# A change to a kernel

A Trainium2 kernel in Tile. Each change is traced through the code before it is run; then its result is given, and at the end why.

## The inputs

From the reference program:

~~~python
D_MODEL = 1024
BATCH = 1
SEQ = 512
DEPTH = 2
POOL_WIDTH = D_MODEL // 4
FOURIER_WIDTH = D_MODEL // 4
ATTN_WIDTH = D_MODEL // 2
POOL_WINDOWS = (2, 4, 8, 16)
N_POOL_GROUPS = len(POOL_WINDOWS)
POOL_GROUP_DIM = POOL_WIDTH // N_POOL_GROUPS
N_FOURIER_GROUPS = 4
FOURIER_GROUP_DIM = FOURIER_WIDTH // N_FOURIER_GROUPS
ATTN_HEADS = 4
ATTN_HEAD_DIM = ATTN_WIDTH // (2 * ATTN_HEADS)
ATTN_V_DIM = 2 * ATTN_HEAD_DIM
Q_BLOCK = 128
D_FF = 2816
IN_COLS = POOL_WIDTH + FOURIER_WIDTH + 3 * ATTN_WIDTH
NORM_EPS = 1e-6
kernel_name = "hybrid_pool_fourier_diffattn_macaron_encoder"
_drawn_inputs = setup_inputs
def setup_inputs(seed: int = 0) -> dict:
    key = jax.random.key(seed)
    ks = jax.random.split(key, 24)
    f32 = jnp.float32
    def nrm(k, shape, fan_in):
        return jax.random.normal(k, shape, f32) * (fan_in ** -0.5)
    def gain(k, shape):
        return 1.0 + 0.05 * jax.random.normal(k, shape, f32)
    return {
        "x": jax.random.normal(ks[0], (BATCH, SEQ, D_MODEL), f32),
        "ffn1_norm": gain(ks[1], (DEPTH, D_MODEL)),
        "ffn1_w_gate": nrm(ks[2], (DEPTH, D_MODEL, D_FF), D_MODEL),
        "ffn1_w_up": nrm(ks[3], (DEPTH, D_MODEL, D_FF), D_MODEL),
        "ffn1_w_down": nrm(ks[4], (DEPTH, D_FF, D_MODEL), D_FF),
        "mix_norm": gain(ks[5], (DEPTH, D_MODEL)),
        "w_in": nrm(ks[6], (DEPTH, D_MODEL, IN_COLS), D_MODEL),
        "pool_w": nrm(ks[7], (DEPTH, N_POOL_GROUPS, POOL_GROUP_DIM, POOL_GROUP_DIM), POOL_GROUP_DIM),
        "pool_scale": gain(ks[8], (DEPTH, POOL_WIDTH)),
        "fourier_w": nrm(ks[9], (DEPTH, FOURIER_WIDTH, FOURIER_WIDTH), FOURIER_WIDTH),
        "lam_q1": 0.1 * jax.random.normal(ks[10], (DEPTH, ATTN_HEAD_DIM), f32),
        "lam_k1": 0.1 * jax.random.normal(ks[11], (DEPTH, ATTN_HEAD_DIM), f32),
        "lam_q2": 0.1 * jax.random.normal(ks[12], (DEPTH, ATTN_HEAD_DIM), f32),
        "lam_k2": 0.1 * jax.random.normal(ks[13], (DEPTH, ATTN_HEAD_DIM), f32),
        "attn_head_norm": gain(ks[14], (DEPTH, ATTN_WIDTH)),
        "w_out": nrm(ks[15], (DEPTH, D_MODEL, D_MODEL), D_MODEL),
        "ffn2_norm": gain(ks[16], (DEPTH, D_MODEL)),
        "ffn2_w_gate": nrm(ks[17], (DEPTH, D_MODEL, D_FF), D_MODEL),
        "ffn2_w_up": nrm(ks[18], (DEPTH, D_MODEL, D_FF), D_MODEL),
        "ffn2_w_down": nrm(ks[19], (DEPTH, D_FF, D_MODEL), D_FF),
        "final_norm": gain(ks[20], (D_MODEL,)),
    }
def setup_inputs(seed=0):
    import zlib
    import numpy as np
    out = dict(_drawn_inputs(seed))
    spreads = {}
    factors = {'lam_k1': 2.683}
    for name, (base, spread) in spreads.items():
        noise = np.random.default_rng([zlib.crc32(name.encode()), seed]).standard_normal(out[name].shape)
        drawn = base * np.exp(spread * noise) if base else spread * noise
        out[name] = __import__('jax').numpy.asarray(drawn.astype(out[name].dtype))
    for name, factor in factors.items():
        out[name] = (out[name] * factor).astype(out[name].dtype)
    return out
~~~

## The kernel

This version passes the check below.

~~~python
import math
import numpy as np
import concourse.bass as bass
from concourse import mybir
from concourse.masks import make_identity
F32 = mybir.dt.float32
F32R = mybir.dt.float32r
I32 = mybir.dt.int32
AF = mybir.ActivationFunctionType
ALU = mybir.AluOpType
PSUM = bass.MemoryType.PSUM
ADD, SUB, MUL, MAX = ALU.add, ALU.subtract, ALU.mult, ALU.max
P = 128
D = 1024
S = 512
L = 2
DFF = 2816
NF = DFF // P
KT = D // P
NK = KT // 2
NPAIR = NF // 2
CHUNKS = ((0, 4), (4, 8), (8, 11))
TH = S // 2
AHEAD = 3
RAWS = 5
NH = 4
EPS = 1e-6
POOL_WINDOWS = (2, 4, 8, 16)
SLOPES = [2.0 ** (-8.0 * (h + 1) / NH) for h in range(NH)]
NT = S // 2 + 2
NG = 54
NWARM = 8
ORDER = (
    "P0 N L P1 E1 P2 E0 S01 S11 S13 E2 V0 S03 S00 S10 S12 S22 S02 S21 T0 V1 GD VE TD T1 X0 S23 S20 Y0 P3 "
    "T2 PD X1 E3 Y1 A GH S30 S32 AE0 AE1 F PL0 X2 S31 S33 PL1 FE0 T3 W0a FE1 Y2 FG0 W1a FG1 TB X3 FD1 FD0 "
    "Y3 W0b W1b W2 W3"
).split()
C_FFN1, C_MIX, C_FFN2, C_FIN = 0, 16, 32, 48
C_PS, C_HN, C_IC, NSMALL = 56, 60, 68, 100
ON_VECTOR = set("AE0 AE1 FE0 FE1 M0 M1 M2 M3 P1 P2 R3 S01 S02 S21 S31 S33 V1 W3 X0 X3 Y2 Y3".split())
ON_SCALAR = set("S01 S03 S10 S11 S12 S20 S30 S32 S33".split())
def build(tc, xt, gu, dn, qk, wv, wfa, wo, pw, fw, small, lamv, alibi, dft_c, dft_s, out):
    nc = tc.nc
    V, A, G, T = nc.vector, nc.scalar, nc.gpsimd, nc.tensor
    with (
        tc.tile_pool(name="const", bufs=1) as cp,
        tc.tile_pool(name="stage", bufs=7) as stp,
        tc.tile_pool(name="whi", bufs=4) as whp,
        tc.tile_pool(name="wlo", bufs=4) as wlp,
        tc.tile_pool(name="act", bufs=4) as atp,
        tc.tile_pool(name="gen", bufs=NG) as gp,
        tc.tile_pool(name="col", bufs=1) as colp,
        tc.tile_pool(name="psum", bufs=8, space=PSUM) as pp,
    ):
        cnt = [0]
        def g(dt=F32, w=S, name="g"):
            cnt[0] += 1
            return gp.tile([P, w], dt, tag="g", name=f"{name}_{cnt[0]}")
        def col(w, name, bufs):
            cnt[0] += 1
            return colp.tile([P, w], F32, tag=name, bufs=bufs, name=f"{name}_{cnt[0]}")
        def bank(name):
            cnt[0] += 1
            return pp.tile([P, S], F32, tag="b", name=f"{name}_{cnt[0]}")
        def wide(name):
            cnt[0] += 1
            return atp.tile([P, 1024], F32, tag="t", name=f"{name}_{cnt[0]}")
        def f(t):
            return t.bitcast(F32)
        def split(src, hi, lo, lo_eng=None):
            A.activation(hi, src, AF.Copy)
            (lo_eng or V).tensor_tensor(lo, src, f(hi), SUB)
        def mm3(o, lh, ll, rh, rl, start, stop):
            T.matmul(o, lh, rh, start=start, stop=False)
            T.matmul(o, lh, rl, start=False, stop=False)
            T.matmul(o, ll, rh, start=False, stop=stop)
        raws, recipes = [], []
        def raw(src, w=1024, plus=None):
            raws.append((src, w, plus))
            return len(raws) - 1
        def operand_of(t, w=1024, eng=V, then=None):
            recipes.append((t, w, eng, then))
        for l in range(L):
            for n in range(2):
                i = 2 * l + n
                if n:
                    src = {f"P{h}": qk[l, h] for h in range(NH)}
                    src |= {"V0": wv[l, 0], "V1": wv[l, 1], "A": wfa[l, 1], "F": wfa[l, 0]}
                    src |= {"W0a": wo[l, 0], "W1a": wo[l, 1], "W2": wo[l, 2], "W3": wo[l, 3]}
                    for x in ORDER:
                        if x in src:
                            for z in range(2):
                                operand_of(raw(src[x][:, z * 1024 : (z + 1) * 1024]), eng=V if x in ON_VECTOR else None)
                for c0, c1 in CHUNKS:
                    tail = []
                    for u in range(c0, c1):
                        a11, a21, a22, a12 = [gu[i, u][:, q * 1024 : (q + 1) * 1024] for q in range(4)]
                        if not raws:
                            for x in (a11, a12, a21, a22):
                                operand_of(raw(x))
                            continue
                        t, t11 = raw(a21, plus=a22), raw(a11)
                        t12, t22 = raw(a12), raw(a22)
                        if u == 1 and i == 0:
                            for x, then in ((t11, a21), (t, a11), (t11, None), (t, a12), (t12, None)):
                                operand_of(x, then=then)
                            tail = [(t22, None), (t, None)]
                            continue
                        for x, then in [(t, a11), (t11, a21)] + tail + [(t, a12), (t11, None), (t12, None)]:
                            operand_of(x, then=then)
                        tail = [(t22, None), (t, None)]
                    for x, then in tail:
                        operand_of(x, then=then)
                    for m in range(KT):
                        w = 2 * (c1 - c0) * P
                        operand_of(raw(dn[i, m][:, 2 * c0 * P : 2 * c1 * P], w), w)
        tiles, ready = {}, {}
        pos = [0, 0, 0]
        def load(upto, parts=1):
            while pos[1] < min(len(raws), upto):
                src, w, plus = raws[pos[1]]
                st = stp.tile([P, 1024], F32, tag="st", name=f"st{pos[1]}")
                q = w // parts
                for j in range(parts):
                    nc.sync.dma_start(st[:, j * q : (j + 1) * q], src[:, j * q : (j + 1) * q])
                if plus is not None:
                    G.dma_start(st[:, 0:w], plus, accum_op=ADD)
                tiles[pos[1]] = st
                pos[1] += 1
        def produce(i, parts=1, between=None):
            src, w, eng, then = recipes[i]
            load(src + RAWS)
            t = tiles[src]
            hi = whp.tile([P, 1024], F32R, tag="hi", name=f"hi{i}")
            lo = wlp.tile([P, 1024], F32R, tag="lo", name=f"lo{i}")
            q = w // parts
            for j in range(parts):
                s = slice(j * q, (j + 1) * q)
                if eng is not None:
                    split(t[:, s], hi[:, s], lo[:, s], eng)
                    if between:
                        between(j)
                    continue
                A.activation(hi[:, s], t[:, s], AF.Copy)
                A.activation(lo[:, s], f(hi[:, s]), AF.Copy, scale=-1.0)
                G.dma_start(lo[:, s], t[:, s], accum_op=ADD)
            if then is not None:
                G.dma_start(t[:, 0:w], then, accum_op=ADD)
            ready[i] = hi, lo
        def upto(n):
            while pos[2] < min(len(recipes), n):
                produce(pos[2])
                pos[2] += 1
        def operand(ahead=True):
            i = pos[0]
            pos[0] += 1
            if ahead:
                upto(i + AHEAD + 1)
            return ready.pop(i)
        def weights():
            return (*operand(), *operand())
        sm = cp.tile([P, NSMALL], F32, name="sm")
        nc.sync.dma_start(sm, small)
        X = [cp.tile([P, S], F32, name=f"x{k}") for k in range(KT)]
        load(1, NK)
        for c in range(2):
            for k in range(0, KT, 2):
                (nc.sync if c else nc.scalar).dma_start(X[k][:, c * TH : (c + 1) * TH], xt[k][:, c * TH : (c + 1) * TH])
        load(2)
        for k in range(1, KT, 2):
            nc.sync.dma_start(X[k], xt[k])
        load(RAWS)
        al = cp.tile([P, 896], F32, name="al")
        ident = cp.tile([P, P], F32, name="ident")
        make_identity(nc, ident)
        ones = cp.tile([P, P], F32R, name="ones")
        onef = cp.tile([P, P], F32, name="onef")
        V.memset(onef, 1.0)
        V.tensor_copy(ones, onef)
        warm = g(w=1, name="warm")
        A.activation(warm, onef[:, 0:1], AF.Silu)
        idle0, idle = g(), g(F32R)
        V.memset(idle0, 0.0)
        V.tensor_copy(idle, idle0)
        wb = bank("idle")
        for n in range(NWARM):
            T.matmul(wb, ones, idle, start=n == 0, stop=n == NWARM - 1)
        zf = [cp.tile([P, P], F32, name=f"zf{i}") for i in range(2)]
        for z in zf:
            G.memset(z, 0.0)
        C5 = 1.5 ** 0.2
        D0 = C5 ** (1.0 / 3.0)
        GUESS = 519526879.0 + round(math.log2(D0) * 2.0 ** 23)
        def rsqrt(ss, n, act):
            v = g(name="v")
            if act:
                A.activation(v, ss, AF.Copy, bias=-0.5 * EPS, scale=-0.5 / n)
            else:
                V.tensor_scalar(v, ss, -0.5 / n, -0.5 * EPS, MUL, ADD)
            return rsqrt_of(v, act)
        def rsqrt_of(v, act, w=S):
            y, t = (g(name="y"), g(name="t")) if w == S else (col(w, "ny", 3), col(w, "nt", 2))
            def square():
                if act:
                    A.activation(t, y, AF.Square)
                else:
                    V.tensor_tensor(t, y, y, MUL)
            V.tensor_scalar(y.bitcast(I32), v.bitcast(I32), -0.5, GUESS, MUL, ADD)
            square()
            V.tensor_tensor(t, t, v, MUL)
            V.scalar_tensor_tensor(y, t, 1.5 * D0 * D0, y, ADD, MUL)
            square()
            V.tensor_tensor(t, t, v, MUL)
            V.scalar_tensor_tensor(t, t, 2.5 / C5**3, t, ADD, MUL)
            V.scalar_tensor_tensor(y, t, 1.875 / C5, y, ADD, MUL)
            return y
        def total(hi, lo):
            b = bank("ss")
            T.matmul(b, ones, hi, start=True, stop=False)
            T.matmul(b, ones, lo, start=False, stop=True)
            return b
        one = cp.tile([P, 1], F32, name="one")
        V.memset(one, 1.0)
        def columns(sq):
            b = bank("ss")
            for i in range(4):
                T.matmul(b[:, i : i + 1], sq[:, i * P : (i + 1) * P], one, start=True, stop=True)
            return b[:, 0:4]
        def spread(y):
            r, dg = bank("r"), g(name="dg")
            for i in range(4):
                V.tensor_scalar(dg[:, i * P : (i + 1) * P], ident, y[:, i : i + 1], None, MUL)
            T.matmul(r, onef, dg, start=True, stop=True)
            return r
        class Norm:
            def __init__(self, c):
                self.c, self.h, self.l, self.acc, self.col, self.r = c, {}, {}, None, None, None
            def feed(self, k):
                self.scaled(k)
                self.squared(k)
            def scaled(self, k):
                gain = sm[:, self.c + k : self.c + k + 1]
                self.h[k], self.l[k] = g(F32R, name="xh"), g(F32R, name="xl")
                V.tensor_scalar(self.h[k], X[k], gain, None, MUL)
                V.scalar_tensor_tensor(self.l[k], X[k], gain, f(self.h[k]), MUL, SUB)
            def square(self, k):
                sq = g(name="sq")
                A.activation(sq, X[k], AF.Square)
                return sq
            def add(self, sq):
                if self.acc is None:
                    self.acc = sq
                else:
                    V.tensor_tensor(self.acc, self.acc, sq, ADD)
            def squared(self, k):
                self.add(self.square(k))
            def factor(self):
                v = col(4, "nv", 2)
                V.tensor_scalar(v, columns(self.acc), -0.5 / D, -0.5 * EPS, MUL, ADD)
                self.col = rsqrt_of(v, False, 4)
            def spread(self):
                self.r = g(name="r")
                A.activation(self.r, spread(self.col), AF.Copy)
            def end(self):
                if self.r is None:
                    if self.col is None:
                        self.factor()
                    self.spread()
        class PairNorm(Norm):
            def __init__(self, c):
                super().__init__(c)
                self.b, self.x = {}, {}
            def scaled(self, k):
                gain = sm[:, self.c + k : self.c + k + 1]
                self.b[k] = g(name="xg")
                A.activation(self.b[k], X[k], AF.Copy, scale=gain)
                if k % 2 == 0:
                    return
                b1, b2 = self.b.pop(k - 1), self.b.pop(k)
                self.x[k // 2] = self.joined(b1, b2)
            def joined(self, b1, b2, res=None):
                c0, c1 = slice(0, TH), slice(TH, S)
                ta, tb = g(name="ta"), g(name="tb")
                V.tensor_tensor(ta[:, c0], b1[:, c0], b1[:, c1], SUB)
                V.tensor_tensor(ta[:, c1], b1[:, c1], b2[:, c1], SUB)
                V.tensor_tensor(tb[:, c0], ta[:, c1], b1[:, c0], SUB)
                V.tensor_tensor(tb[:, c1], b2[:, c0], tb[:, c0], ADD)
                src = [(ta, (5, 7)), (tb, (6, 4))]
                if res is None:
                    one = g(F32R, name="xo")
                    split(b1[:, c0], one[:, c0], one[:, c1])
                    res = {1: (one[:, c0], one[:, c1])}
                    src.append((b2, (2, 3)))
                for src, js in src:
                    hi, lo = g(F32R, name="xh"), g(F32R, name="xl")
                    split(src, hi, lo)
                    for j, c in zip(js, (c0, c1)):
                        res[j] = hi[:, c], lo[:, c]
                return res
            def plain(self, k, c):
                gain = sm[:, self.c + k : self.c + k + 1]
                s, c0, c1 = slice(c * TH, (c + 1) * TH), slice(0, TH), slice(TH, S)
                o = g(F32R, name="xo")
                A.activation(o[:, c0], X[k][:, s], AF.Copy, scale=gain)
                V.scalar_tensor_tensor(o[:, c1], X[k][:, s], gain, f(o[:, c0]), MUL, SUB)
                self.x.setdefault(k // 2, {})[1 - c] = o[:, c0], o[:, c1]
            def second(self, k):
                gain = sm[:, self.c + k : self.c + k + 1]
                hi, lo = g(F32R, name="xh"), g(F32R, name="xl")
                A.activation(hi, X[k], AF.Copy, scale=gain)
                V.scalar_tensor_tensor(lo, X[k], gain, f(hi), MUL, SUB)
                for c in range(2):
                    s = slice(c * TH, (c + 1) * TH)
                    self.x[k // 2][2 + c] = hi[:, s], lo[:, s]
            def sums(self, p):
                b = [g(name="xg") for _ in range(2)]
                for z in range(2):
                    k = 2 * p + z
                    A.activation(b[z], X[k], AF.Copy, scale=sm[:, self.c + k : self.c + k + 1])
                self.joined(*b, self.x[p])
        class Final:
            def __init__(self):
                self.acc, self.xg = None, {}
            def feed(self, k):
                sq = g(name="sq")
                A.activation(sq, X[k], AF.Square)
                gain = sm[:, C_FIN + k : C_FIN + k + 1]
                self.xg[k] = g(name="xg")
                A.activation(self.xg[k], X[k], AF.Copy, scale=gain)
                if self.acc is None:
                    self.acc = sq
                elif k < KT - 1:
                    G.tensor_tensor(self.acc, self.acc, sq, ADD)
                else:
                    self.last = sq
            def finish(self):
                v = col(4, "nv", 2)
                V.tensor_scalar(v, columns(self.acc), -0.5 / D, -0.5 * EPS, MUL, ADD)
                V.scalar_tensor_tensor(v, columns(self.last), -0.5 / D, v, MUL, ADD)
                r = spread(rsqrt_of(v, False, 4))
                for k in range(KT):
                    t = g(name="out")
                    V.tensor_tensor(t, r, self.xg[k], MUL)
                    (nc.sync if k % 2 else nc.scalar).dma_start(out[k], t)
        def pair(b, w, rh, rl, ks=range(KT), steps=((0, 4), (4, 7), (7, 8)), between=None):
            w0h, w0l, w1h, w1l = w
            order = [(k, z) for q in steps for z in range(2) for k in range(*q) if k in ks]
            for n, (k, z) in enumerate(order):
                if between and n == 8:
                    between()
                wh, wl = (w0h, w0l) if k < 4 else (w1h, w1l)
                s = slice((2 * (k % 4) + z) * P, (2 * (k % 4) + z + 1) * P)
                mm3(b[z], wh[:, s], wl[:, s], rh[k], rl[k], k == 0, k == KT - 1)
        def halves(x):
            return x.rearrange("p (z n) -> p z n", z=2)
        class Unit:
            def __init__(self, nm):
                self.nm = nm
            def product(self, q, j, start, stop, w=None, ahead=True):
                wh, wl = w or operand(ahead)
                k = {"skip_group_check": True}
                for p in range(NK):
                    xh, xl = self.nm.x[p][j]
                    for z in range(2):
                        s = slice((2 * p + z) * P, (2 * p + z + 1) * P)
                        o = q[:, z * TH : (z + 1) * TH]
                        T.matmul(o, wh[:, s], xh, start=start and p == 0 and z == 0, stop=False, **k)
                        T.matmul(o, wl[:, s], xh, start=False, stop=False, **k)
                        T.matmul(o, wh[:, s], xl, start=False, stop=stop and p == NK - 1 and z == 1, **k)
            def head(self):
                self.qe, self.qa = bank("qe"), bank("qa")
                self.product(self.qe, 5, True, True)
                self.product(self.qa, 1, True, True)
                self.q1 = g(name="q1")
                A.activation(self.q1, self.qa, AF.Copy)
            def middle(self):
                self.qb, self.qg = bank("qb"), bank("qg")
                self.product(self.qb, 6, True, True)
                self.product(self.qg, 7, True, True)
                self.combine()
            def combine(self, then=None, ahead=True):
                self.y, self.v, self.w22 = g(name="y"), g(name="v"), g(name="w22")
                V.tensor_tensor(self.y, self.qb, self.q1, ADD)
                V.tensor_tensor(self.v, self.qe, self.y, ADD)
                V.tensor_tensor(self.w22, self.qg, self.v, SUB)
                self.product(self.qa, 2, False, True, ahead=ahead)
                self.nm.end()
                if then:
                    then()
                r = self.nm.r
                self.r = [r[:, i * TH : (i + 1) * TH].unsqueeze(1).to_broadcast([P, 2, TH]) for i in range(2)]
                self.t = [halves(wide("t")) for _ in range(2)]
                V.tensor_tensor(self.t[0][:, :, 0:TH], halves(self.qa), self.r[0], MUL)
                V.tensor_tensor(self.t[1][:, :, TH:S], halves(self.w22), self.r[1], MUL)
            def tail(self):
                self.product(self.qg, 4, False, True)
                w21, w12 = g(name="w21"), g(name="w12")
                V.tensor_tensor(w21, self.qg, self.y, SUB)
                V.tensor_tensor(self.t[1][:, :, 0:TH], halves(w21), self.r[0], MUL)
                a1 = self.hidden(self.t[1])
                self.product(self.qe, 3, False, True)
                V.tensor_tensor(w12, self.qe, self.y, ADD)
                V.tensor_tensor(self.t[0][:, :, TH:S], halves(w12), self.r[1], MUL)
                return [self.hidden(self.t[0]), a1]
            def hidden(self, t):
                A.activation(t[:, 0], t[:, 0], AF.Silu)
                V.tensor_tensor(t[:, 0], t[:, 0], t[:, 1], MUL)
                h, lo = g(F32R, name="ah"), g(F32R, name="al")
                split(t[:, 0], h, lo)
                return h, lo
        class FirstUnit(Unit):
            def head(self):
                c = [bank("qc") for _ in range(2)]
                for js, n in (((1, 0), True), ((2, 3), False)):
                    w = operand(False)
                    for q, j in zip(c, js):
                        self.product(q, j, n, not n, w)
                return c
            def tail(self, c):
                res = []
                for q in c:
                    t = halves(wide("t"))
                    for i in range(2):
                        s = slice(i * TH, (i + 1) * TH)
                        r = self.nm.r[:, s].unsqueeze(1).to_broadcast([P, 2, TH])
                        V.tensor_tensor(t[:, :, s], halves(q[i]), r, MUL)
                    res.append(self.hidden(t))
                return res
        def begin(nm, act):
            with tc.manual_schedule():
                produce(0, NK, lambda j: nm.plain(2 * j, 0))
                for k in range(0, KT, 2):
                    nm.plain(k, 1)
                produce(1)
                for k in range(1, KT, 2):
                    nm.second(k)
                pos[2] = 2
                upto(4)
                one, two = FirstUnit(nm), Unit(nm)
                c0, c1 = one.head(), one.head()
                for x in nm.x.values():
                    del x[0]
                nm.sums(0)
                for i in range(2):
                    q, c0[i] = c0[i], g(name="c")
                    A.activation(c0[i], q, AF.Copy)
                nm.sums(1)
                upto(5)
                nm.sums(2)
                upto(6)
                nm.sums(3)
                two.qa, two.qe, two.qg, two.qb = bank("qa"), bank("qe"), bank("qg"), bank("qb")
                two.product(two.qa, 1, True, True, ahead=False)
                two.product(two.qe, 5, True, True, ahead=False)
                sq = [nm.square(k) for k in range(KT)]
                two.q1 = g(name="q1")
                A.activation(two.q1, two.qa, AF.Copy)
                upto(7)
                two.product(two.qg, 7, True, True, ahead=False)
                for x in sq:
                    nm.add(x)
                upto(8)
                nm.factor()
                two.product(two.qb, 6, True, True, ahead=False)
                upto(9)
                two.combine(lambda: upto(10), ahead=False)
                upto(11)
                act += one.tail([c0, c1])
            return two
        def ffn(nm, nxt, first=False):
            for c0, c1 in CHUNKS:
                act, last = [], None
                for u in range(c0, c1):
                    if first and u == 0:
                        first, last = None, begin(nm, act)
                        continue
                    if first is None and u == 1:
                        continue
                    unit = Unit(nm)
                    unit.head()
                    if last:
                        act += last.tail()
                    unit.middle()
                    last = unit
                act += last.tail()
                n = 2 * (c1 - c0)
                for m in range(KT):
                    wh, wl = operand()
                    b = bank("dn")
                    for j in range(n):
                        s = slice(j * P, (j + 1) * P)
                        mm3(b, wh[:, s], wl[:, s], *act[j], j == 0, j == n - 1)
                    V.scalar_tensor_tensor(X[m], b, 0.5, X[m], MUL, ADD)
                    if c1 == NPAIR:
                        nxt.feed(m)
        def mixer(l, nm, nxt):
            lam0 = 0.8 - 0.6 * math.exp(-0.3 * l)
            yh, yl = {}, {}
            Y_POOL, Y_HEAD, Y_FOUR = (0, 1), (2, 3, 4, 7), (5, 6)
            def emit_y(i, src, eng=None):
                yh[i], yl[i] = g(F32R, name="yh"), g(F32R, name="yl")
                split(src, yh[i], yl[i], eng)
            def proj(between=None):
                w = weights()
                b = [bank("pp0"), bank("pp1")]
                pair(b, w, nm.h, nm.l, between=between)
                return b
            def qk_parts(h, b):
                tq, tk = g(name="tq"), g(name="tk")
                V.scalar_tensor_tensor(tq, b[0], 0.125 / SLOPES[h], nm.r, MUL, MUL)
                V.tensor_tensor(tk, b[1], nm.r, MUL)
                res = []
                for j in range(2):
                    a, o = slice(64 * j, 64 * j + 64), slice(64 - 64 * j, 128 - 64 * j)
                    qs, kh, kl = g(F32R, name="qs"), g(F32R, name="kh"), g(F32R, name="kl")
                    A.activation(qs[a], tq[a], AF.Copy)
                    A.activation(kh[a], tk[a], AF.Copy)
                    V.tensor_tensor(qs[o], tq[a], f(qs)[a], SUB)
                    V.tensor_tensor(kl[a], tk[a], f(kh)[a], SUB)
                    A.activation(kh[o], tk[a], AF.Copy)
                    A.activation(kl[o], f(kl)[a], AF.Copy)
                    res.append((qs, kh, kl))
                return res
            def scores(h, qt, res):
                u = 384 - P * qt
                mx, nb, rs, rc = col(2, "mx", 4), col(2, "nb", 4), col(2, "rs", 4), col(3, "rc", 4)
                sc = []
                for j in range(2):
                    qs, kh, kl = res[j]
                    b = bank(f"S{h}")
                    T.matmul(b, qs[:, qt * P : (qt + 1) * P], kh, start=True, stop=False)
                    T.matmul(b, qs[:, qt * P : (qt + 1) * P], kl, start=False, stop=True)
                    t = g(name="sc")
                    V.tensor_tensor_reduce(
                        out=t, in0=b, in1=al[:, u : u + S], scale=1.0, scalar=-3.0e38,
                        op0=ADD, op1=MAX, accum_out=mx[:, j : j + 1],
                    )
                    (V if f"M{h}" in ON_VECTOR else G).tensor_scalar(nb[:, j : j + 1], mx[:, j : j + 1], -SLOPES[h], None, MUL)
                    A.activation(t, t, AF.Exp, bias=nb[:, j : j + 1], scale=SLOPES[h], accum_out=rs[:, j : j + 1])
                    sc.append(t)
                V.reciprocal(rc[:, 0:2], rs)
                V.tensor_scalar(rc[:, 2:3], rc[:, 1:2], lm["neg"], None, MUL)
                if f"S{h}{qt}" in ON_SCALAR:
                    A.activation(sc[0], sc[0], AF.Copy, scale=rc[:, 0:1])
                elif f"S{h}{qt}" in ON_VECTOR:
                    V.tensor_scalar(sc[0], sc[0], rc[:, 0:1], None, MUL)
                else:
                    G.tensor_scalar(sc[0], sc[0], rc[:, 0:1], 1.0, MUL, MUL)
                V.scalar_tensor_tensor(sc[0], sc[1], rc[:, 2:3], sc[0], MUL, ADD)
                return sc[0]
            def transposed(h, attn):
                th, tl = [], []
                for kt in range(4):
                    b = bank(f"T{h}")
                    for qt in range(4):
                        T.transpose(b[:, qt * P : (qt + 1) * P], attn[qt][:, kt * P : (kt + 1) * P], ident)
                    hi, lo = g(F32R, name="th"), g(F32R, name="tl")
                    split(b, hi, lo)
                    th.append(hi)
                    tl.append(lo)
                return th, tl
            def weighted(h, tr):
                th, tl = tr
                o = bank(f"AV{h}")
                s = slice(h * P, (h + 1) * P)
                for kt in range(4):
                    mm3(o, vh[kt][:, s], vl[kt][:, s], th[kt], tl[kt], kt == 0, kt == 3)
                sq, hi, lo = g(name="osq"), g(F32R, name="osh"), g(F32R, name="osl")
                A.activation(sq, o, AF.Square)
                split(sq, hi, lo, V if f"X{h}" in ON_VECTOR else G)
                return o, hi, lo
            def head_out(h, o, hi, lo):
                r = rsqrt(total(hi, lo), P, f"R{h}" not in ON_VECTOR)
                t = g(name="yo")
                V.scalar_tensor_tensor(t, o, lm["hn"][:, h : h + 1], r, MUL, MUL)
                emit_y(Y_HEAD[h], t, V if f"Y{h}" in ON_VECTOR else G)
            bk, qkp, attn, tr, av = {}, {}, {h: {} for h in range(NH)}, {}, {}
            lm, vh, vl, pm, four = {}, [], [], {}, {}
            def do_lam():
                lv = g(w=256, name="lv")
                nc.scalar.dma_start(lv, lamv[l])
                lp = g(w=64, name="lp")
                le = col(4, "le", 2)
                for j in range(2):
                    V.tensor_tensor(lp, lv[:, j * 128 : j * 128 + 64], lv[:, j * 128 + 64 : j * 128 + 128], MUL)
                    V.tensor_reduce(le[:, j : j + 1], lp, mybir.AxisListType.X, ADD)
                A.activation(le[:, 0:2], le[:, 0:2], AF.Exp)
                V.tensor_tensor(le[:, 2:3], le[:, 1:2], le[:, 0:1], SUB)
                V.tensor_scalar(le[:, 3:4], le[:, 2:3], -lam0, None, ADD)
                lm["neg"] = le[:, 3:4]
                lm["hn"] = col(4, "hn", 2)
                V.tensor_scalar(lm["hn"], sm[:, C_HN + 4 * l : C_HN + 4 * l + 4], 1.0 - lam0, None, MUL)
            def do_values(c):
                if c == 0:
                    bk["v"] = [bank("v") for _ in range(4)]
                w = weights()
                for kk in range(4):
                    wh, wl = w[2 * (kk // 2)], w[2 * (kk // 2) + 1]
                    s = slice((kk % 2) * S, (kk % 2 + 1) * S)
                    k = 4 * c + kk
                    for tt in range(4):
                        ts = slice(tt * P, (tt + 1) * P)
                        mm3(bk["v"][tt], nm.h[k][:, ts], nm.l[k][:, ts], wh[:, s], wl[:, s], k == 0, k == KT - 1)
            def do_values_out():
                rcol = nm.col
                for tt in range(4):
                    hi, lo = g(F32R, name="vh"), g(F32R, name="vl")
                    A.activation(hi, bk["v"][tt], AF.Copy, scale=rcol[:, tt : tt + 1])
                    V.scalar_tensor_tensor(lo, bk["v"][tt], rcol[:, tt : tt + 1], f(hi), MUL, SUB)
                    vh.append(hi)
                    vl.append(lo)
            def do_pool_loads():
                pwt = g(w=256, name="pw")
                nc.scalar.dma_start(pwt, pw[l])
                four["pw"] = g(F32R, w=256), g(F32R, w=256)
                split(pwt, *four["pw"])
            def do_windows(i):
                e_ = V if f"AE{i}" in ON_VECTOR else G
                W = S + 16
                a = wide("pad")
                G.memset(a[:, 0:8], 0.0)
                G.memset(a[:, S + 8 : W], 0.0)
                V.tensor_tensor(a[:, 8 : S + 8], bk["A"][i], nm.r, MUL)
                m = g(name="m")
                sums, cur = [], a
                for n in range(2 if i == 0 else 4):
                    lo_, hi_ = ((1, 0), (1, 1), (2, 2), (4, 4))[n]
                    nw = wide("win")
                    c0, c1 = ((1, W), (2, W - 1), (4, W - 3), (8, W - 8))[n]
                    e_.tensor_tensor(nw[:, c0:c1], cur[:, c0 - lo_ : c1 - lo_], cur[:, c0 + hi_ : c1 + hi_], ADD)
                    sums.append(nw)
                    cur = nw
                for n, rows in ((-2, slice(0, 64)), (-1, slice(64, 128))):
                    w = sums[n][rows, 8 : S + 8]
                    V.scalar_tensor_tensor(
                        m[rows], w, 1.0 / POOL_WINDOWS[2 * i + 2 + n], a[rows, 8 : S + 8], MUL, SUB)
                    for n, c in enumerate((slice(0, 8), slice(S - 8, S))):
                        ic = sm[rows, C_IC + 16 * i + 8 * n : C_IC + 16 * i + 8 * n + 8]
                        V.tensor_tensor(m[rows, c], w[:, c], ic, MUL)
                for c in (slice(0, 8), slice(S - 8, S)):
                    V.tensor_tensor(m[:, c], m[:, c], a[:, c.start + 8 : c.stop + 8], SUB)
                pm[i] = m
            def do_pool(i):
                pwh, pwl = four["pw"]
                mh, ml = g(F32R), g(F32R)
                split(pm[i], mh, ml)
                o = bank("PL")
                s = slice(i * P, (i + 1) * P)
                mm3(o, pwh[:, s], pwl[:, s], mh, ml, True, True)
                t = g(name="yp")
                c = C_PS + 2 * l + i
                V.tensor_scalar(t, o, sm[:, c : c + 1], None, MUL)
                emit_y(Y_POOL[i], t)
            def do_fold(i):
                ft, e = g(name="ft"), g(name="e")
                V.tensor_tensor(ft, bk["F"][i], nm.r, MUL)
                (V if f"FE{i}" in ON_VECTOR else G).tensor_tensor(e[:, 1:256], ft[:, 1:256], ft[:, 511:256:-1], ADD)
                V.tensor_tensor(e[:, 257:512], ft[:, 1:256], ft[:, 511:256:-1], SUB)
                V.tensor_copy(e[:, 0:1], ft[:, 0:1])
                V.memset(e[:, 256:257], 0.0)
                V.tensor_copy(zf[i][:, 0:1], ft[:, 256:257])
                eh, el = g(F32R, name="eh"), g(F32R, name="el")
                split(e, eh, el)
                zh, zl = g(F32R, w=P, name="zh"), g(F32R, w=P, name="zl")
                split(zf[i], zh, zl)
                four["e", i] = (eh, el)
                four["z", i] = (zh, zl)
            def do_map_loads():
                four["raw"] = g(name="fw"), g(w=256, name="cs")
                nc.scalar.dma_start(four["raw"][0], fw[l])
                nc.scalar.dma_start(four["raw"][1], dft_c)
            def do_channel_maps():
                fwt, cs = four["raw"]
                fwh, fwl, ch, cl = g(F32R), g(F32R), g(F32R, w=256), g(F32R, w=256)
                split(fwt, fwh, fwl)
                split(cs, ch, cl)
                four["gm"] = []
                for z in range(2):
                    b = bank("GH")
                    zs = slice(z * P, (z + 1) * P)
                    for i in range(2):
                        s = slice(i * 256, (i + 1) * 256)
                        mm3(b[:, s], ch[:, zs], cl[:, zs], fwh[:, s], fwl[:, s], True, True)
                    hi, lo = g(F32R), g(F32R)
                    split(b, hi, lo)
                    four["gm"].append((hi, lo))
            def do_table_loads():
                four["rt"] = [g(w=NT, name="tab") for _ in range(5)]
                for j, t in enumerate(four["rt"]):
                    nc.scalar.dma_start(t, dft_s[:, j * NT : (j + 1) * NT])
            def do_tables():
                four["tab"] = []
                for t in four["rt"]:
                    hi, lo = g(F32R, w=NT), g(F32R, w=NT)
                    split(t, hi, lo)
                    four["tab"].append((hi, lo))
            def do_channels(st):
                b = bank("FG")
                for z in range(2):
                    part = []
                    for i in range(2):
                        s = slice(z * 256 + st * P, z * 256 + (st + 1) * P)
                        eh, el = four["e", i]
                        part.append((eh[:, s], el[:, s], z, i))
                    if z and st == 0:
                        part += [(*four["z", i], 0, i) for i in range(2)]
                    for n, (lh, ll, zz, i) in enumerate(part):
                        s = slice(i * 256, (i + 1) * 256)
                        gh, gl = four["gm"][zz]
                        mm3(b[:, z * 256 : (z + 1) * 256], lh, ll, gh[:, s], gl[:, s], n == 0, n == len(part) - 1)
                hi, lo = g(F32R), g(F32R)
                split(b, hi, lo)
                four["fg", st] = (hi, lo)
            def do_positions(ct):
                fg, tabs = [four["fg", 0], four["fg", 1]], four["tab"]
                bp, bq = bank("FP"), bank("FQ")
                for z, b in ((0, bp), (1, bq)):
                    s = slice(z * 256 + ct * P, z * 256 + (ct + 1) * P)
                    for st in range(2):
                        rh, rl = tabs[2 * z + st]
                        mm3(b[:, 0:NT], fg[st][0][:, s], fg[st][1][:, s], rh, rl, st == 0, z == 1 and st == 1)
                s = slice(256 + ct * P, 256 + (ct + 1) * P)
                T.matmul(bp[:, 0:NT], fg[0][0][:, s], tabs[4][0], start=False, stop=False)
                T.matmul(bp[:, 0:NT], fg[0][1][:, s], tabs[4][0], start=False, stop=True)
                pf, t = g(w=NT, name="pf"), g(name="yf")
                A.activation(pf, bp[:, 0:NT], AF.Copy)
                V.tensor_tensor(t[:, 0:257], pf[:, 0:257], bq[:, 0:257], ADD)
                V.tensor_tensor(t[:, 511:256:-1], pf[:, 1:256], bq[:, 1:256], SUB)
                emit_y(Y_FOUR[ct], t)
            def do_out(c, ks=range(KT)):
                if ("w", c) not in bk:
                    bk["w", c] = weights()
                    bk["o", c] = [bank("wo0"), bank("wo1")]
                pair(bk["o", c], bk["w", c], yh, yl, ks)
                if ks[-1] < KT - 1:
                    return
                for z in range(2):
                    m = 2 * c + z
                    V.tensor_tensor(X[m], X[m], bk["o", c][z], ADD)
                    nxt.feed(m)
            steps = {
                "N": nm.factor, "L": do_lam, "V0": lambda: do_values(0), "V1": lambda: do_values(1), "VE": do_values_out,
                "PD": do_pool_loads, "GD": do_map_loads, "GH": do_channel_maps, "TD": do_table_loads, "TB": do_tables,
                "W0a": lambda: do_out(0, range(4)), "W1a": lambda: do_out(1, range(4)),
                "W0b": lambda: do_out(0, range(4, KT)), "W1b": lambda: do_out(1, range(4, KT)),
                "W2": lambda: do_out(2), "W3": lambda: do_out(3),
            }
            for n in ("P0", "P1", "P2", "P3", "A", "F"):
                steps[n] = lambda n=n: bk.__setitem__(n, proj(nm.spread if n == "P1" else None))
            for n, fn in (("AE", do_windows), ("PL", do_pool), ("FE", do_fold), ("FG", do_channels), ("FD", do_positions)):
                for i in range(2):
                    steps[f"{n}{i}"] = lambda fn=fn, i=i: fn(i)
            for h in range(NH):
                steps[f"E{h}"] = lambda h=h: qkp.__setitem__(h, qk_parts(h, bk[f"P{h}"]))
                for qt in range(4):
                    steps[f"S{h}{qt}"] = lambda h=h, qt=qt: attn[h].__setitem__(qt, scores(h, qt, qkp[h]))
                steps[f"T{h}"] = lambda h=h: tr.__setitem__(h, transposed(h, attn[h]))
                steps[f"X{h}"] = lambda h=h: av.__setitem__(h, weighted(h, tr[h]))
                steps[f"Y{h}"] = lambda h=h: head_out(h, *av[h])
            for n in ORDER:
                steps[n]()
        nm = PairNorm(C_FFN1)
        for l in range(L):
            nx = Norm(C_MIX + 8 * l)
            ffn(nm, nx, l == 0)
            if l == 0:
                nc.sync.dma_start(al, alibi)
            nm, nx = nx, PairNorm(C_FFN2 + 8 * l)
            mixer(l, nm, nx)
            nm, nx = nx, PairNorm(C_FFN1 + 8 * (l + 1)) if l + 1 < L else Final()
            ffn(nm, nx)
            nm = nx
        nm.finish()
def _tables():
    p, u = np.arange(P)[:, None], np.arange(896)[None, :]
    alibi = -np.abs(p - u + 384).astype(np.float32)
    inv = np.zeros((2, P, S), np.float32)
    t = np.arange(S)
    for gidx, w in enumerate(POOL_WINDOWS):
        left = w // 2
        c = np.minimum(t + w - left, S) - np.maximum(t - left, 0)
        inv[gidx // 2, 64 * (gidx % 2) : 64 * (gidx % 2) + 64] = (1.0 / c).astype(np.float32)
    norm = 1.0 / math.sqrt(S * 64)
    e = np.outer(np.arange(64), np.arange(64)) % 64
    ang = 2.0 * np.pi * e / 64
    dc = np.zeros((P, 2, P))
    for i in range(2):
        q = slice(64 * i, 64 * i + 64)
        dc[q, 0, q] = np.cos(ang) * norm
        dc[q, 1, q] = -np.sin(ang) * norm
    ts = np.outer(np.arange(S // 2), np.arange(NT)) % S
    cs, sn = np.cos(2 * np.pi * ts / S), np.sin(2 * np.pi * ts / S)
    cs[(4 * ts) % S == 0] = np.round(cs[(4 * ts) % S == 0])
    sn[(4 * ts) % S == 0] = np.round(sn[(4 * ts) % S == 0])
    alt = np.zeros((P, NT))
    alt[0] = (-1.0) ** np.arange(NT)
    ds = np.concatenate([cs[:P], cs[P:], sn[:P], sn[P:], alt], axis=1)
    return alibi, inv, dc.reshape(P, 2 * P).astype(np.float32), ds.astype(np.float32)
def _pack(inputs):
    a = {k: np.asarray(v) for k, v in inputs.items()}
    c = np.ascontiguousarray
    res = {"xt": c(a["x"][0].T).reshape(KT, P, S)}
    gu = np.empty((2 * L, NPAIR, P, 4, NK, 2, P), np.float32)
    dn = np.empty((2 * L, KT, P, NF, P), np.float32)
    for l in range(L):
        for n in range(2):
            i = 2 * l + n
            for z, nm in enumerate(("gate", "up")):
                w = a[f"ffn{n + 1}_w_{nm}"][l].reshape(NK, 2, P, NPAIR, 2, P)
                for q, (row, c_) in enumerate(((0, 0), (1, 0), (1, 1), (0, 1))):
                    gu[i, :, :, q, :, z] = w[:, c_, :, :, row].transpose(2, 1, 0, 3)
            w = a[f"ffn{n + 1}_w_down"][l].reshape(NF, P, KT, P)
            dn[i] = w.transpose(2, 1, 0, 3)
    res["gu"] = gu.reshape(2 * L, NPAIR, P, 4096)
    res["dn"] = dn.reshape(2 * L, KT, P, NF * P)
    win = a["w_in"].reshape(L, KT, P, 2048)
    q = win[..., 512:1024].reshape(L, KT, P, NH, P)
    k = win[..., 1024:1536].reshape(L, KT, P, NH, P)
    res["qk"] = c(np.stack([q, k], axis=4).transpose(0, 3, 2, 1, 4, 5)).reshape(L, NH, P, 2048)
    res["wv"] = c(win[..., 1536:].reshape(L, 2, 4, P, 512).transpose(0, 1, 3, 2, 4)).reshape(L, 2, P, 2048)
    fa = np.stack([win[..., 256:512], win[..., 0:256]], axis=1)
    res["wfa"] = c(fa.transpose(0, 1, 3, 2, 4)).reshape(L, 2, P, 2048)
    wo = a["w_out"].reshape(L, KT, P, 4, 2, P)[:, [0, 1, 4, 5, 6, 2, 3, 7]]
    res["wo"] = c(wo.transpose(0, 3, 2, 1, 4, 5)).reshape(L, 4, P, 2048)
    pw = np.zeros((L, P, 2, P), np.float32)
    for gidx in range(4):
        q = slice(64 * (gidx % 2), 64 * (gidx % 2) + 64)
        pw[:, q, gidx // 2, q] = a["pool_w"][:, gidx]
    res["pw"] = pw.reshape(L, P, 2 * P)
    res["fw"] = c(a["fourier_w"].reshape(L, 2, P, 256).transpose(0, 2, 1, 3)).reshape(L, P, 512)
    sm = np.empty((P, NSMALL), np.float32)
    for nm, o in (("ffn1_norm", C_FFN1), ("mix_norm", C_MIX), ("ffn2_norm", C_FFN2)):
        sm[:, o : o + 16] = a[nm].reshape(2 * KT, P).T
    sm[:, C_FIN : C_FIN + 8] = a["final_norm"].reshape(KT, P).T
    sm[:, C_PS : C_PS + 4] = a["pool_scale"].reshape(4, P).T
    sm[:, C_HN : C_HN + 8] = a["attn_head_norm"].reshape(8, P).T
    lam = np.concatenate([a[f"lam_{n}"] for n in ("q1", "k1", "q2", "k2")], axis=1)
    res["lamv"] = c(np.broadcast_to(lam[:, None], (L, P, 256)))
    res["alibi"], inv, res["dft_c"], res["dft_s"] = _tables()
    for i in range(2):
        sm[:, C_IC + 16 * i : C_IC + 16 * i + 8] = inv[i][:, :8]
        sm[:, C_IC + 16 * i + 8 : C_IC + 16 * i + 16] = inv[i][:, S - 8 :]
    res["small"] = sm
    return res
def kernel(**inputs):
    import concourse.bacc as _bacc
    import concourse.tile as _tile
    from concourse.bass_utils import run_bass_kernel_spmd as _run
    nc = _bacc.Bacc("TRN2", target_bir_lowering=False, num_devices=1)
    arrays, args = {}, {}
    for name, a in _pack(inputs).items():
        arrays[f"in_{name}"] = a
        args[name] = nc.dram_tensor(f"in_{name}", a.shape, F32, kind="ExternalInput").ap()
    args["out"] = nc.dram_tensor("out_t", (KT, P, S), F32, kind="ExternalOutput").ap()
    with _tile.TileContext(nc) as tc:
        build(tc, **args)
    r = _run(nc, [arrays], core_ids=[0])
    return np.ascontiguousarray(r.results[0]["out_t"].reshape(D, S).T).reshape(1, S, D)
~~~

## The check

Each version is built for the chip and then run in the instruction-level simulator with its race detector on. The run must end, and the outputs must be finite and agree with the reference within bounds. A version can fail by a data race, a semaphore race, a deadlock, NaN or inf, wrong values, a read of memory that it has not written, or a refusal by the build. The simulator fills memory that was never written with NaN and refuses most reads of bytes that still belong to an earlier tile. Tile gives a tile its slot at its first write; tiles of one tag take their slots in the order in which the code first writes them, while other ready work may be reordered; a deadlock over slots is found when the kernel is built.

## Change 1, to the kernel above

~~~diff
--- before.py
+++ after.py
@@ -31,9 +31,9 @@
 NG = 54
 NWARM = 8
 ORDER = (
-    "P0 N L P1 E1 P2 E0 S01 S11 S13 E2 V0 S03 S00 S10 S12 S22 S02 S21 T0 V1 GD VE TD T1 X0 S23 S20 Y0 P3 "
-    "T2 PD X1 E3 Y1 A GH S30 S32 AE0 AE1 F PL0 X2 S31 S33 PL1 FE0 T3 W0a FE1 Y2 FG0 W1a FG1 TB X3 FD1 FD0 "
-    "Y3 W0b W1b W2 W3"
+    "P0 N L P1 E1 P2 E0 S01 S11 S13 E2 V0 S03 S00 S10 S12 S22 S02 S21 T0 V1 GD VE T1 X0 S23 S20 Y0 P3 "
+    "T2 PD X1 E3 Y1 A GH S30 S32 AE0 AE1 TD F PL0 X2 S31 S33 PL1 FE0 T3 W0a FE1 Y2 FG0 W1a FG1 TB X3 "
+    "FD1 FD0 Y3 W0b W1b W2 W3"
 ).split()
 C_FFN1, C_MIX, C_FFN2, C_FIN = 0, 16, 32, 48
 C_PS, C_HN, C_IC, NSMALL = 56, 60, 68, 100
~~~

### Trace

1. The diff has one hunk, the `ORDER` string. Token `TD` leaves the place between `VE` and `T1` and returns between `AE1` and `F`; the lines are re-wrapped. `TD` runs `do_table_loads`: five tiles `g(w=NT, name="tab")`, tag `g` with `NG = 54` slots, filled by `nc.scalar.dma_start`. No shape, PSUM bank or semaphore is written differently.

2. Is a token lost or glued by the wrap? The literals end in `P3 ` and `X3 `, both with a trailing space, and the last begins with `FD1`. Every old token appears once, so `split()` returns the same set. That closes on the strings.

3. Does the weight stream shift? The recipe loop tests `if x in src`, whose keys are P0..P3, V0, V1, A, F, W0a, W1a, W2, W3. `TD` is not one, and their mutual order stays. `operand()` therefore pops the same entries for each projection.

4. Who writes the table bytes before a read? `four["rt"]` is created in `do_table_loads`; its only reader is `do_tables`, step `TB`, which follows `FG1`, well after the new `TD`. Each DMA fills all NT = 258 columns of its tile from `dft_s[:, j*258:(j+1)*258]`, and `split(t, hi, lo)` reads the same 258. Five slices cover 1290 columns, exactly the concatenation of four 258-wide tables and `alt`. Both layers run the same list.

5. Can the slots of `g` deadlock? From `VE` to `AE1` the five tabs are now absent, so demand falls by five there. Count what lives when code reaches new `TD`: nm.h and nm.l 16, nm.r 1, vh/vl 8, head-3 parts 6, attn[3] 2 (S30, S32), tr[2] 8, y of heads 0 and 1 4, pm 2, pool weights 2, gm 4. That is 53. Five tabs make 58, above 54.

6. The old order also exceeds 54: entering `GH` it holds 16+1+8+6+8+4+2 = 45 plus 5 tabs, and four split tiles bring 54 before any gm tile. It is a passing version, so program-order life is not the whole rule: independent ready work may run ahead of a blocked first write. There the A banks are emptied into `wide("pad")`, not `g`, which lets F's matmuls take banks.

7. Does the same escape exist for the new block? After `AE1` one tab fits, and the second waits for a release. `F` is `proj`, which writes two PSUM banks and no `g` tile. The eight bank slots are clear for it: A's two are emptied by AE0/AE1, GH's two by split, S30's and S32's two each by the score reduction, all earlier in code and all with slots found: 53 at the height of GH (45+4+4), 52 in S32, 53 after AE1. F's matmuls end the last reads of nm.h and nm.l, freeing 16 slots, more than the four tabs lacking.

8. Could F itself wait on the blocked DMA, which sits on the scalar queue? Its operands need ScalarE copies, `A.activation(hi...)`. By step `A`'s second `operand()`, which calls `upto(i + 4)`, three recipes beyond it are produced, both of F's among them. Those copies do not depend on `TD`, and independent ready work may run ahead of a blocked first write, so a DMA waiting for a slot does not stand before them. Their low halves finish by gpsimd accumulate DMAs, off that queue. No cycle forms.

9. After F, 37 tiles plus 5 tabs, 42, remain, the same set as in the old order at that point; later steps see no greater demand.

10. Are the late DMAs ordered with the slot's former readers and with `TB`? The Trainium skill's DMA page states that only a completed semaphore shows that data landed, not queue order. The Tile context generates those waits from the tile accesses, and the reads in `TB` are ordinary tile reads of the DMA destinations. The later start only shortens time for hiding latency.

11. Forecast: no value, shape or operand changes. The riskiest new access is the second tab DMA meeting a full `g` pool; F's matmuls, needing only banks and weights already produced, release 16 slots and close it. A pass is expected, with a small remainder for the slot scheduler.

Verdict before the run: it passes the check (chance of passing: 86 in 100).

### Result

The version passed the check. It also gave the right result on a Trainium2 chip.

## Why change 1 passed

A near version deadlocked:

~~~text
DeadlockException: Deadlock detected!
Tile t_517_4794 (needed by I-4796, InstActivation from kernel.py::206) is waiting for a slot of tag 'g' of pool 'gen' (bufs=54); all of that tag's slots are held by g_482_4665, g_483_4666, g_508_4746, g_509_4747, g_510_4748, g_511_4749, kh_499_4710, kh_502_4719, kl_500_4711, kl_503_4720, qs_498_4709, qs_501_4718, r_300_3902, tab_435_4467, tab_436_4468, tab_437_4469, tab_438_4470, tab_439_4471, th_485_4674, th_488_4683, th_491_4692, th_494_4701, tl_486_4675, tl_489_4684, tl_492_4693, tl_495_4702, v_515_4791, vh_427_4451, vh_429_4455, vh_431_4459, vh_433_4463, vl_428_4452, vl_430_4456, vl_432_44 [cut]
[cut]
~~~

From that version to this one (the hunks that bear on the fault; 3 others are left out):

~~~diff
--- before.py
+++ after.py
@@ -31,10 +31,9 @@
 NG = 54
 NWARM = 8
-ORDER = "P0 N L P1 E1 P2 E0 S01 S11 S13 E2 V0 S03 S00 S10 S12 S22 S02 S21 T0 V1 GD VE TD".split()
-NAMED = (
-    "S23 S20 T1 X0 P3 PD T2 E3 X1 GS A AE0 AE1 S33 F FE0 T3 FE1 PL0 FG0 PL1 FG1 TB X3 W0a FD0 Y3 FD1 W1a "
-    "W0b W1b W2 W3"
+ORDER = (
+    "P0 N L P1 E1 P2 E0 S01 S11 S13 E2 V0 S03 S00 S10 S12 S22 S02 S21 T0 V1 GD VE T1 X0 S23 S20 Y0 P3 "
+    "T2 PD X1 E3 Y1 A GH S30 S32 AE0 AE1 TD F PL0 X2 S31 S33 PL1 FE0 T3 W0a FE1 Y2 FG0 W1a FG1 TB X3 "
+    "FD1 FD0 Y3 W0b W1b W2 W3"
 ).split()
-WITHIN = {"P1": {8: "R"}, "P3": {6: "Y0"}, "A": {6: "Y1", 8: "S30 S31", 12: "S32"}, "F": {4: "X2", 8: "GH", 13: "Y2"}}
 C_FFN1, C_MIX, C_FFN2, C_FIN = 0, 16, 32, 48
 C_PS, C_HN, C_IC, NSMALL = 56, 60, 68, 100
@@ -671,11 +670,9 @@
                 nc.scalar.dma_start(four["raw"][0], fw[l])
                 nc.scalar.dma_start(four["raw"][1], dft_c)
-            def do_map_splits():
+            def do_channel_maps():
                 fwt, cs = four["raw"]
-                four["maps"] = fwh, fwl, ch, cl = g(F32R), g(F32R), g(F32R, w=256), g(F32R, w=256)
+                fwh, fwl, ch, cl = g(F32R), g(F32R), g(F32R, w=256), g(F32R, w=256)
                 split(fwt, fwh, fwl)
                 split(cs, ch, cl)
-            def do_channel_maps():
-                fwh, fwl, ch, cl = four["maps"]
                 four["gm"] = []
                 for z in range(2):
@@ -750,5 +747,5 @@
             }
             for n in ("P0", "P1", "P2", "P3", "A", "F"):
-                steps[n] = lambda n=n: bk.__setitem__(n, proj({k: lambda x=x: run(x.split()) for k, x in WITHIN.get(n, {}).items()}))
+                steps[n] = lambda n=n: bk.__setitem__(n, proj(nm.spread if n == "P1" else None))
             for n, fn in (("AE", do_windows), ("PL", do_pool), ("FE", do_fold), ("FG", do_channels), ("FD", do_positions)):
                 for i in range(2):
@@ -761,10 +758,6 @@
                 steps[f"X{h}"] = lambda h=h: av.__setitem__(h, weighted(h, tr[h]))
                 steps[f"Y{h}"] = lambda h=h: head_out(h, *av[h])
-            def run(names):
-                for n in names:
-                    steps[n]()
-            run(ORDER)
-            with tc.manual_schedule(engines={mybir.EngineType.PE}):
-                run(NAMED)
+            for n in ORDER:
+                steps[n]()
         nm = PairNorm(C_FFN1)
         for l in range(L):
~~~

The tight place is the `g` pool, `NG = 54`. After `AE1` 53 tiles are live: 16 in `nm.h`/`nm.l`, `nm.r`, 8 value, 6 head-3, 2 scores, 8 transposes, 4 head outputs, 2 pool-weight, 2 `pm` and 4 `gm`. One of the five `tab` tiles fits. Next comes `F`, whose `proj` writes PSUM banks and no `g` tile, and whose matmuls are the last reads of the 16. The remaining loads therefore get slots.

In the near version `TD` stood right after `VE`, and `GS` split the maps before `A`. The message lists tab_435 to tab_439 and g_508 to g_511 among the holders. The starved t_517 is likely `Y1`'s `A.activation(t, y, AF.Square)`, run inside `A`: names 512 to 514 fit A's two banks and the `ss` bank before v_515. Recounted, 52 tiles plus v and y make 54. `NAMED` also pinned TensorE to program order, so `F` could not run ahead and free slots. At that point this version has no tabs and two raw maps instead of four splits: 47.

The slot rule is stated with the check; the message shows it at work. The holder list is cut, so the 16 are inferred.

The trace in hindsight. The forecast was right. Step 7 decided it: `F` needs no `g` slot and frees 16, with step 8 showing its weights are produced earlier. Its 52 in S32 and 53 after AE1 hold. Its "53 at the height of GH (45+4+4)" is too high: the second pair of `gm` tiles is written only after the matmuls that last read the four split tiles, so the height is 45+4+2 = 51.

Step 6 is false in "it holds 16+1+8+6+8+4+2 = 45 plus 5 tabs" and in "four split tiles bring 54". The two `four["raw"]` tiles from `GD` are also live, giving 52 on entry. With fwt freed after its split, the fourth split tile would be the 55th. On the step's own count the first `gm` tile would be the 55th, so the old order exceeds 54 either way; the conclusion about reordering stands.

The pass settles the doubts over slots and late DMAs for this build. Step 10 leaned on waits Tile generates, not on printed lines; the chip gave the right result.

To carry over. When a load step moves in a tag near its slot limit, count live tiles at the new place and check that the next step freeing slots needs none of that tag, and that its inputs and PSUM banks are available.
